# A change to a kernel

A Trainium2 kernel in Tile. Each change is traced through the code before it is run; then its result is given, and at the end why.

## The inputs

From the reference program:

~~~python
D_MODEL = 1024
BATCH = 1
SEQ = 1024
DEPTH = 2
GRID_W = 64
CTX_LEN = 256
EPS = 1e-6
POOL_GROUPS = 4
POOL_WINDOWS = (2, 4, 8, 16)
POOL_WIDTH = D_MODEL // 4
POOL_GROUP_DIM = POOL_WIDTH // POOL_GROUPS
HEAD_DIM = 128
N_Q_HEADS = (D_MODEL - POOL_WIDTH) // HEAD_DIM
N_KV_HEADS = 2
ATT_WIDTH = N_Q_HEADS * HEAD_DIM
KV_WIDTH = N_KV_HEADS * HEAD_DIM
Q_BLOCK = 128
ROPE_THETA = 10000.0
ROPE_FREQS = HEAD_DIM // 4
EVEN_SPLITS = (POOL_WIDTH, 2 * POOL_WIDTH, 2 * POOL_WIDTH + ATT_WIDTH,
               2 * POOL_WIDTH + ATT_WIDTH + KV_WIDTH, 2 * POOL_WIDTH + ATT_WIDTH + 2 * KV_WIDTH)
EVEN_IN = 2 * POOL_WIDTH + 2 * ATT_WIDTH + 2 * KV_WIDTH
EVEN_MIX = POOL_WIDTH + ATT_WIDTH
HY_ORDER = 2
HY_WIDTH = 3 * D_MODEL // 4
HY_EMB = 33
HY_BANDS = (HY_EMB - 1) // 2
HY_HIDDEN = 64
HY_DECAY_TARGET = 1e-2
HY_FAST_DECAY = 0.3
HY_SLOW_DECAY = 1.5
FN_WIDTH = D_MODEL - HY_WIDTH
ODD_IN = (HY_ORDER + 2) * HY_WIDTH + 2 * FN_WIDTH
ODD_MIX = HY_WIDTH + FN_WIDTH
def setup_inputs(seed=0):
    out = dict(first_inputs(seed))
    for name, value in second_inputs(seed + 1).items():
        if name != "x":
            out[name + "_2"] = value
    return out
def setup_inputs(seed=0):
    import zlib
    import numpy as np
    out = dict(_drawn_inputs(seed))
    spreads = {}
    factors = {'ctx': 8.0,
     'c_ctx': 5.512,
     'b_mod': 5.807,
     'norm_g': 2.7,
     'pool_scale': 5.599,
     'q_norm_g': 8.0,
     'k_norm_g': 8.0,
     'hy_conv_b': 8.0,
     'hy_b1': 7.104,
     'hy_b2': 5.239,
     'hy_freq': 8.0,
     'ssm_a_re_2': 200.0,
     'ssm_a_im_2': 28.344,
     'ssm_log_dt_2': 30.288,
     'ssm_b_re_2': 39.384,
     'ssm_b_im_2': 39.648,
     'ssm_c_re_2': 39.376,
     'ssm_c_im_2': 39.736}
    for name, (base, spread) in spreads.items():
        noise = np.random.default_rng([zlib.crc32(name.encode()), seed]).standard_normal(out[name].shape)
        drawn = base * np.exp(spread * noise) if base else spread * noise
        out[name] = jnp.asarray(drawn.astype(out[name].dtype))
    for name, factor in factors.items():
        out[name] = (out[name] * factor).astype(out[name].dtype)
    return out
~~~

## The kernel

This version passes the check below. Parts that the changes do not touch are left out, as marked.

~~~python
import math
from contextlib import ExitStack
from itertools import chain
import numpy as np
import concourse.bass as bass
import concourse.tile as tile
from concourse import mybir
from concourse.masks import make_identity
F32 = mybir.dt.float32
F32R = mybir.dt.float32r
AF = mybir.ActivationFunctionType
ALU = mybir.AluOpType
# ... lines 13 to 15 left out
P = 128
D = 1024
KT = D // P
L = 1024
HB = 512
CTX = 256
NT = 40
NS = 5
# ... lines 24 to 27 left out
HALVES = (slice(0, HB), slice(HB, 2 * HB))
# ... lines 29 to 37 left out
class Work:
    def __init__(self, gen, rate=0.0):
        self.gen, self.rate, self.due = gen, rate, 0.0
    def go(self):
        self.due += self.rate
        while self.due >= 1.0:
            self.due -= 1.0
            next(self.gen, None)
    def drain(self):
        for _ in self.gen:
            pass
# ... lines 49 to 77 left out
class Core:
# ... lines 79 to 81 left out
        self.pool = ctx.enter_context(tc.tile_pool(name="sb", bufs=1))
        self.psum = ctx.enter_context(tc.tile_pool(name="ps", bufs=1, space=PSUM))
# ... lines 84 to 86 left out
        self.inv = self.c("inv", [P, 4])
# ... lines 88 to 100 left out
        for _ in range(n):
            self.go()
    def with_work(self, gen, fg, rate):
        w = Work(gen, rate)
        self.work.insert(0, w)
        fg()
        w.drain()
        self.work.remove(w)
    def lagged(self, tasks):
        use = None
        for product, nxt in tasks:
            ps = product()
            if use:
                use[0](use[1])
            use = (nxt, ps)
        use[0](use[1])
    def c(self, name, shape, dt=F32):
        return self.pool.tile(list(shape), dt, name=name, tag="c_" + name, bufs=1)
    def t(self, name, shape=(P, L), dt=F32):
        return self.pool.tile(list(shape), dt, name=name, tag="t", bufs=NT)
    def tr(self, name, shape=(P, L)):
        return self.t(name, shape, F32R)
    def s(self, name, shape, tag, bufs, dt=F32):
        return self.pool.tile(list(shape), dt, name=name, tag=tag, bufs=bufs)
    def scr(self, name, shape, dt=F32):
        return self.dram.tile(list(shape), dt, name=name, tag="d_" + name, bufs=1)
    def psB(self, name="pB", shape=(P, L)):
        return self.psum.tile(list(shape), F32, name=name, tag="B", bufs=2)
    def psb(self, name="pb", shape=(P, HB)):
        return self.psum.tile(list(shape), F32, name=name, tag="b", bufs=4)
    def v(self, name, i=0, n=1):
        o = VOFF[name] + i
        return self.vec[:, o:o + n]
    def weights(self, src, shape, big=False):
# ... lines 135 to 146 left out
        ps = [self.psB("pf4") for _ in range(2)]
# ... lines 148 to 154 left out
    def mm3(self, ps, lh, ll, rh, rl, first, last):
        mm = self.nc.tensor.matmul
        mm(ps, lh, rh, start=first, stop=False)
        mm(ps, lh, rl, start=False, stop=False)
        mm(ps, ll, rh, start=False, stop=last)
    def gemm(self, ps, w, acts, cols, order=None):
# ... lines 161 to 168 left out
        self.nc.vector.tensor_tensor(l, src, h.bitcast(F32), op=ALU.subtract)
    def colsum(self, ps, acc, n, which, col0=0):
        for j in range(n):
            self.nc.tensor.matmul(ps[:, col0 + j:col0 + j + 1], acc[:, j * P:(j + 1) * P],
                                  self.inv[:, which:which + 1], start=True, stop=True)
# ... lines 174 to 192 left out
    def rms_half(self, xs, acc, hv, gain, shift, outs, n=HB):
        nc = self.nc
        m = n // P
        pc = self.psb("pc")
# ... lines 197 to 266 left out
    def panel(self, src, acts, name="pB", w=None):
        w = w or self.weights(src, [P, KT, P])
        pB = self.psB(name)
        for hv in HALVES:
            self.gemm(pB[:, hv], w, acts, hv)
        return pB
# ... lines 273 to 281 left out
        for _ in range(3):
# ... lines 283 to 293 left out
        hs = [(self.tr("hh"), self.tr("hl")) for _ in range(KT)]
# ... lines 295 to 302 left out
    def pool_windows(self, i, pv):
# ... lines 304 to 311 left out
        add = lambda o, x, y: nc.vector.tensor_tensor(o, x, y, op=ALU.add)
# ... lines 313 to 323 left out
        for r, win in zip((slice(0, 64), slice(64, 128)), wins):
            nc.vector.scalar_tensor_tensor(dt[r], win[r, 8:8 + L], self.poolc[r, i:i + 1], u[r, 8:8 + L],
                                           op0=ALU.mult, op1=ALU.subtract)
            for e, t0 in ((0, 0), (8, L - 8)):
# ... lines 328 to 330 left out
                nc.vector.tensor_tensor(dt[r, t0:t0 + 8], et[r], u[r, 8 + t0:16 + t0], op=ALU.subtract)
        return dt
    def pool_mix(self, i, dt, sg):
        nc = self.nc
        for hv in HALVES:
            pw = self.psb("pw")
            nc.tensor.matmul(pw, self.poolw[:, i], dt[:, hv], start=True, stop=True)
            nc.vector.scalar_tensor_tensor(sg[:, hv], pw, self.v("pool_scale", i), sg[:, hv],
                                           op0=ALU.mult, op1=ALU.mult)
        nc.gpsimd.dma_start(self.y_d[i], sg)
    def rope(self, qg, out):
        nc = self.nc
        rt = self.t("rt")
        for hv in HALVES:
            pr = self.psb("prot")
            nc.tensor.matmul(pr, self.rotT, qg[:, hv], start=True, stop=True)
# ... lines 347 to 358 stand in the diff
        wsrc = d["w_ev"]
        self.rp_c, self.rp_s = self.t("rp_c"), self.t("rp_s")
        nc.sync.dma_start(self.rp_c, d["rope"][0])
        nc.sync.dma_start(self.rp_s, d["rope"][1])
        self.bg_d = self.scr("bg_d", [6, P, L])
        self.q_d = self.scr("q_d", [6, 2, P, L])
        self.y_d = self.scr("y_d", [5, P, L])
        w2 = [self.weights(wsrc[14 + h], [P, KT, P]) for h in range(2)]
# ... lines 367 to 372 left out
        kc = self.tr("kc", (P, 2, 2, CTX))
        vH = [self.tr("vH", (P, 4, CTX)) for _ in range(2)]
        vL = [self.tr("vL", (P, 4, CTX)) for _ in range(2)]
        vC = self.tr("vC", (P, 2, 2, CTX))
        def gate(h):
            def use(pg):
                sg = self.t("bg")
                nc.scalar.activation(sg, pg, AF.Silu)
# ... lines 381 to 414 stand in the diff
                    pr = self.psb("pkr")
                    self.bcast(pr, r[:, 4 * i:4 * i + 4], 4)
                    nc.vector.tensor_tensor(kr[:, hv], kr[:, hv], pr, op=ALU.mult)
                self.split(kr, kh, kl)
                pr = self.psb("pkr")
                self.bcast(pr, r2, 2)
                nc.vector.tensor_tensor(kc2, kc2, pr[:, :CTX], op=ALU.mult)
                self.split(kc2, kc[:, kv, 0], kc[:, kv, 1])
                ks.append((kh, kl, kc[:, kv, 0], kc[:, kv, 1]))
            return product, use
        ws = []
        def value(j):
            def product():
                if not ws:
                    ws.extend(self.weights(d["w_ev_v"][i], [P, 4, CTX]) for i in range(2))
                pv = self.psb("pv")
                for i in range(2):
                    tt = 2 * j + i
                    acts = hs if tt < 8 else hc
                    cols = slice((tt % 8) * P, (tt % 8 + 1) * P)
                    for k in range(KT):
                        h, l = acts[k]
                        wh, wl = ws[k // 4]
                        self.mm3(pv[:, i * CTX:(i + 1) * CTX], h[:, cols], l[:, cols],
                                 wh[:, k % 4], wl[:, k % 4], k == 0, k == KT - 1)
                        if k % 2:
                            self.go()
                return pv
            def use(pv):
                if j < 4:
                    s2 = slice((2 * j) % 4, (2 * j) % 4 + 2)
                    self.split(pv, vH[j // 2][:, s2], vL[j // 2][:, s2])
                else:
                    self.split(pv, vC[:, 0], vC[:, 1])
            return product, use
        pooled = {}
        def pool_value(i):
            def use(pa):
                pooled[i] = self.pool_windows(i, pa)
            return (lambda: self.panel(wsrc[i], hs, "pav")), use
        def pool_gate(i):
            def use(pg):
                sg = self.t("sg")
                nc.scalar.activation(sg, pg, AF.Silu)
                self.pool_mix(i, pooled[i], sg)
# ... lines 460 to 465 left out
    def ev_attn(self, ks, vs, scls):
# ... lines 467 to 477 left out
        def scores(h, pr, es):
            qh, ql, scl, _ = heads[h]
            kh, kl, kch, kcl = ks[h // 3]
            pc = self.psb("psc")
            for i in range(2):
# ... lines 483 to 490 left out
                st = self.s("st", [P, 8], "st", 6)
                sq = scl[:, qt:qt + 1]
# ... lines 493 to 506 left out
        def output(h, pr, es):
            dc = slice((h // 3) * P, (h // 3 + 1) * P)
            pts = {}
            def weights_t(g):
                pt = self.psb("pt")
                for j in range(2):
                    kt = 2 * g + j
                    for i in range(2):
                        ec, em = es[i]
                        src = ec[:, kt * P:(kt + 1) * P] if kt < 2 else em[:, (kt - 2) * P:(kt - 1) * P]
# ... lines 517 to 521 left out
            def product(g):
                pT = pts.pop(g)
                for j in range(2):
                    kt = 2 * g + j
                    if kt < 2:
                        vh, vl = vC[:, 0, kt, dc], vC[:, 1, kt, dc]
                    else:
                        tt = kt - 2
                        vh, vl = vH[tt // 4][:, tt % 4, dc], vL[tt // 4][:, tt % 4, dc]
                    c2 = slice(j * CTX, (j + 1) * CTX)
                    self.mm3(po[:, :CTX], vh, vl, pT[:, 0, c2], pT[:, 1, c2], kt == 0, kt == 9)
# ... lines 533 to 557 left out
        units = [(h, pr) for h in range(6) for pr in range(4)]
        head(0)
        es = []
        for _ in scores(*units[0], es):
# ... lines 562 to 587 left out
    def out_proj(self, wsrc, acts, evac, order=None, first_half=None, res=None):
# ... lines 589 to 612 left out
    def hy_filters(self):
# ... lines 614 to 624 left out
        ts, stt = nc.vector.tensor_scalar, nc.vector.scalar_tensor_tensor
# ... lines 626 to 629 left out
        src = None
        for li in range(2):
            a, y = self.s("ha", [P, HB], "s2", NS), self.s("hn", [P, HB], "s2", NS)
            pb = self.psb("ph")
# ... lines 634 to 645 left out
            src = self.s("hd", [P, HB], "s2", NS)
# ... lines 647 to 650 left out
        hs = self.tr("hs", (P, 2, HB))
# ... lines 652 to 661 left out
    def cpair(self, out, a, b, sg):
        tt = self.nc.vector.tensor_tensor
        o = out.rearrange("p x c n -> p (x c) n")
        ends, mid = o[:, 0::3], o[:, 2:0:-1]
        bs = b[:, ::-1]
        tt(ends if sg > 0 else mid, a, bs, op=ALU.subtract)
        tt(mid if sg > 0 else ends, a, bs, op=ALU.add)
    def dft8(self, x, sg, sl):
        nc = self.nc
        tt, stt = nc.vector.tensor_tensor, nc.vector.scalar_tensor_tensor
        sh = (P, 4, 2, P)
        r = math.sqrt(0.5)
        S, Dd = self.t("fS", sh), self.t("fD", sh)
        nxt = x(0)
        yield None
        for j in range(2):
            a, b = nxt
            tt(S[:, sl[j]], a, b, op=ALU.add)
            tt(Dd[:, sl[j]], a, b, op=ALU.subtract)
            if j == 0:
                nxt = x(1)
            yield None
        TU = self.t("fT", sh)
        tt(TU[:, 0:2], S[:, 0:2], S[:, 2:4], op=ALU.add)
        tt(TU[:, 2:4], S[:, 0:2], S[:, 2:4], op=ALU.subtract)
        X = self.t("fX", sh)
        tt(X[:, 0], TU[:, 0], TU[:, 1], op=ALU.add)
        tt(X[:, 1], TU[:, 0], TU[:, 1], op=ALU.subtract)
        self.cpair(X[:, 2:4], TU[:, 2], TU[:, 3], sg)
        yield 0, X
        yield None
        Q = self.s("fQ", [P, 2, 2, P], "s2", NS)
        tt(Q[:, 0], Dd[:, 1], Dd[:, 3], op=ALU.subtract)
        tt(Q[:, 1], Dd[:, 1], Dd[:, 3], op=ALU.add)
        A = self.t("fA", sh)
        self.cpair(A[:, 0:2], Dd[:, 0], Dd[:, 2], sg)
        self.cpair(A[:, 2:4], Q[:, 0], Q[:, 1], sg)
        X = self.t("fX", sh)
        stt(X[:, 0:2], A[:, 2:4], r, A[:, 0:2], op0=ALU.mult, op1=ALU.add)
        stt(X[:, 2:4], A[:, 2:4], -r, A[:, 0:2], op0=ALU.mult, op1=ALU.add)
        yield 1, X
    T2 = ((0, 4, 2, 6), (1, 7, 5, 3))
# ... lines 704 to 710 stand in the diff
        self.khat = self.scr("khat", [3, 2, 2, 2, P, 4, 2, P])
# ... lines 712 to 718 stand in the diff
            self.split(w[:64], w3[0][:64], w3[1][:64])
            nc.gpsimd.dma_start(w3[0][64:].bitcast(F32), w3[0][:64].bitcast(F32))
# ... lines 721 to 732 stand in the diff
        tt = v.tensor_tensor
        mm = nc.tensor.matmul
        hsr = self.hs2.rearrange("p (a b) -> p b a", b=8)
        cs = slice((2 * o + ct) * CTX, (2 * o + ct + 1) * CTX)
        hk = [self.t("hk", (P, 4, 2, P)) for _ in range(2)]
        h = lambda n: hk[n // 4][:, n % 4]
        acc = self.s("hacc", [P, HB], "s2", NS)
        def taps(n):
            pb = self.psb("pf")
            for i in range(2):
                ob = pb[:, i * CTX:(i + 1) * CTX]
                mm(ob, hsr[:, n + i], w3[0][:, cs], start=True, stop=False)
                mm(ob, hsr[:64, n + i], w3[1][:64, cs], start=False, stop=True)
# ... lines 746 to 748 left out
        for n in range(0, 8, 2):
# ... lines 750 to 753 left out
            dc = dec[n // 4][:, n % 4:n % 4 + 2, ct * P:(ct + 1) * P].unsqueeze(2).to_broadcast([P, 2, 2, P])
            tt(hv, pb.rearrange("p (n d c) -> p n d c", n=2, d=2), dc, op=ALU.mult)
            ab = acc if n == 0 else self.s("hab", [P, HB], "s2", NS)
            nc.scalar.activation(ab, hv.rearrange("p n d c -> p (n d c)"), AF.Abs)
# ... lines 758 to 768 stand in the diff
        col = 6 + 6 * o + 2 * g + ct
        v.tensor_scalar(self.hyw[:, :, col], self.hyw[:, :, col], rn[:, 0:1], None, op0=ALU.mult)
        tt(self.hyb[:, col:col + 1], self.hyb[:, col:col + 1], rn[:, 0:1], op=ALU.mult)
        yield
        pr = self.psb("pl1r")
        mm(pr[:1, :P], rn[:, 1:2], self.ident, start=True, stop=True)
        row = self.s("hrow", [1, P], "s1", 5)
# ... lines 776 to 782 stand in the diff
            for base in (2 * j, 2 * j + 4):
                pb = self.psb("pk")
                p4 = pb.rearrange("p (n c k) -> p n c k", n=2, c=2)
                for i in range(2):
                    m = base + i
                    w = (8 - m) % 8
                    for c, (t0, t1) in enumerate(((fc, fc), (fn, fs))):
                        mm(p4[:, i, c], t0[:, m], h(m)[:, 0], start=True, stop=False)
                        mm(p4[:, i, c], t1[:, w], h(w)[:, 1], start=False, stop=True)
                out.append(p4)
            ev = self.evac(out[1].rearrange("p n c k -> p (n c k)"))
            return out[0], ev.rearrange("p (n c k) -> p n c k", n=2, c=2)
        for r in self.dft8(x, -1, (slice(0, 2), slice(2, 4))):
            if r is not None:
                nc.gpsimd.dma_start(self.khat[g, ct, o, r[0]], r[1])
            yield
    def od_norm(self, xs, acc):
        hs = [(self.tr("hh"), self.tr("hl")) for _ in range(KT)]
# ... lines 801 to 803 left out
    def modulation1(self):
        d = self.d
        self.gate0 = self.c("gate0", [P, KT])
        yield from self.mod_cols(d["w_mod0"], 2, 16, self.gate0)
# ... lines 808 to 810 left out
        for th in range(3):
            yield from self.mod_cols(d["w_mod1"], th, 24 + 8 * th, mod[:, 8 * th:8 * th + 8])
# ... lines 813 to 815 left out
    def conv3(self, ti, pu):
        nc = self.nc
        c0 = self.t("cv")
        nc.scalar.activation(c0, pu, AF.Identity, bias=self.hyb[:, ti:ti + 1], scale=self.hyw[:, 1, ti:ti + 1])
        stt = nc.vector.scalar_tensor_tensor
# ... lines 821 to 829 stand in the diff
            pb = self.psb("ptn")
            for j, t2 in enumerate(order):
                nc.tensor.transpose(pb[:, j * P:(j + 1) * P], cr[:, t2], self.ident)
            nc.scalar.copy(n[:, 4 * i:4 * i + 4], pb.rearrange("p (a b) -> p a b", a=4))
        self.nat[c, part] = n
    def hy_gate(self, c, halves):
        sg = self.nat[c, 3] = self.t("hsg")
        n = L // len(halves)
        for i, pg in enumerate(halves):
            self.nc.scalar.activation(sg[:, i * n:(i + 1) * n], pg, AF.Silu)
# ... lines 840 to 851 stand in the diff
        g, ct = divmod(c, 2)
# ... lines 853 to 889 stand in the diff
            for r in self.dft8(xi, 1, (slice(0, 4, 2), slice(1, 4, 2))):
                if r is not None:
                    i, B = r
                    pb = self.psb("py")
                    for j, t2 in enumerate(self.T2[i]):
                        cs = slice(j * P, (j + 1) * P)
                        mm(pb[:, cs], ic[:, t2], B[:, j, 0], start=True, stop=False)
                        mm(pb[:, cs], isn[:, t2], B[:, j, 1], start=False, stop=True)
                    yield
                    dst = nat[o + 1][:, 4 * i:4 * i + 4]
                    tt(dst, dst, pb.rearrange("p (a b) -> p a b", a=4), op=ALU.mult)
                yield
        z, sg = nat[2], nat[3]
        yield
        sr = sg.rearrange("p (a b) -> p b a", b=8)
        for i in range(2):
            pb = self.psb("ptb")
            for j in range(4):
                nc.tensor.transpose(pb[:, j * P:(j + 1) * P], z[:, self.POS[2 * j + i]], self.ident)
            tt(sr[:, i::2], sr[:, i::2], pb.rearrange("p (a b) -> p a b", a=4), op=ALU.mult)
        if c < 4:
            nc.gpsimd.dma_start(self.y_d[c], sg)
        else:
            y[c] = self.tr("yh"), self.tr("yl")
            self.split(sg, *y[c])
        yield
    def fourier(self, hs, y):
# ... lines 917 to 923 left out
        for i in range(2):
            u = self.t("fu")
            nc.scalar.copy(u, self.panel(w[24 + i], hs, "pfu"))
            us.append(u)
        gates = []
        for m in range(2):
            pg = self.panel(w[26 + m], hs, "pfg")
            sg = self.t("fsg")
# ... lines 932 to 942 left out
        pq = [self.t("fpq", (P, 2, HB)) for _ in range(4)]
        for tt_ in range(8):
# ... lines 945 to 947 left out
            nc.scalar.copy(pq[tt_ // 2][:, tt_ % 2], pb)
# ... lines 949 to 951 left out
        for tt_ in range(8):
            cs = self.t("fcs", (P, 2, HB))
            nc.sync.dma_start(cs, d["fn_cs"][tt_])
            src = pq[tt_ // 2][:, tt_ % 2]
            for m in range(2):
                nc.tensor.matmul(pC[:, m], src[:, m * P:(m + 1) * P], cs[:, 0], start=tt_ == 0, stop=tt_ == 7)
                nc.tensor.matmul(pS[:, m], src[:, CTX + m * P:CTX + (m + 1) * P], cs[:, 1],
                                 start=tt_ == 0, stop=tt_ == 7)
            self.steps(5)
        for m in range(2):
            yd = self.t("yd")
            sS = self.s("fS5", [P, HB], "s2", NS)
            nc.scalar.copy(sS, pS[:, m])
            nc.vector.tensor_tensor(yd[:, :HB], pC[:, m], sS, op=ALU.subtract)
            nc.vector.tensor_tensor(yd[:, L - 1:HB:-1], pC[:, m, 1:], sS[:, 1:], op=ALU.add)
            pn = self.psb("pny")
            for tt_ in range(8):
                src = pq[tt_ // 2][:, tt_ % 2]
                nc.tensor.matmul(pn[:, :1], src[:, m * P:(m + 1) * P], self.altc, start=tt_ == 0, stop=tt_ == 7)
            nc.scalar.copy(yd[:, HB:HB + 1], pn[:, :1])
            nc.vector.tensor_tensor(yd, yd, gates[m], op=ALU.mult)
            y[6 + m] = self.tr("yh"), self.tr("yl")
# ... lines 974 to 980 stand in the diff
        y = [None] * KT
# ... lines 982 to 989 stand in the diff
        self.with_work(self.hy_conv(5, y), lambda: self.fourier(hs, y), 0.25)
        for i in range(4):
            t = self.t("yr")
            nc.sync.dma_start(t, self.y_d[i])
            y[i] = self.tr("yh"), self.tr("yl")
            self.split(t, *y[i])
        return y
    def od_out(self, y, x1_d):
# ... lines 998 to 1004 left out
        self.xf_d = self.scr("xf_d", [D, L])
        norm = self.final_norm(xs, acc)
        self.out_proj(d["w_odo"], y, evac, (0, 1, 2, 3, 4, 6, 7, 5), Work(norm(0), 0.25),
# ... lines 1008 to 1012 left out
        for _ in norm(1):
            pass
    def cmul(self, o_re, o_im, a_re, a_im, b_re, b_im, tmp, conj=False):
        tt = self.nc.vector.tensor_tensor
        tt(o_re, a_re, b_re, op=ALU.mult)
        tt(tmp, a_im, b_im, op=ALU.mult)
        tt(o_re, o_re, tmp, op=ALU.add if conj else ALU.subtract)
        tt(o_im, a_im, b_re, op=ALU.mult)
        tt(tmp, a_re, b_im, op=ALU.mult)
        tt(o_im, o_im, tmp, op=ALU.subtract if conj else ALU.add)
    def s5_prep(self):
        nc, d = self.nc, self.d
        v = nc.vector
        ts, tt, stt = v.tensor_scalar, v.tensor_tensor, v.scalar_tensor_tensor
# ... lines 1027 to 1055 left out
        tt(ang, lre, dt, op=ALU.mult)
        exp(ang, mag)
        tt(ang, lim, dt, op=ALU.mult)
        yield
        n, q, r, r2, sn, cn, A, B, cs_, sn_ = (new() for _ in range(10))
# ... lines 1061 to 1068 left out
        tt(q, q, n, op=ALU.add)
        tt(r2, r, r, op=ALU.mult)
        horner(r2, [1.0 / 362880, -1.0 / 5040, 1.0 / 120, -1.0 / 6], sn)
        stt(sn, sn, 1.0, r, op0=ALU.add, op1=ALU.mult)
        horner(r2, [1.0 / 40320, -1.0 / 720, 1.0 / 24, -0.5], cn)
        ts(cn, cn, 1.0, None, op0=ALU.add)
        tt(A, q, q, op=ALU.mult)
        ts(A, A, 4.0, None, op0=ALU.is_equal)
        ts(B, q, 0.0, None, op0=ALU.is_equal)
        tt(A, B, A, op=ALU.subtract)
        ts(B, q, -1.0, None, op0=ALU.is_equal)
        ts(q, q, 1.0, None, op0=ALU.is_equal)
        tt(B, q, B, op=ALU.subtract)
        tmp = new()
        tt(cs_, cn, A, op=ALU.mult)
        tt(tmp, sn, B, op=ALU.mult)
        tt(cs_, cs_, tmp, op=ALU.subtract)
        tt(sn_, sn, A, op=ALU.mult)
        tt(tmp, cn, B, op=ALU.mult)
        tt(sn_, sn_, tmp, op=ALU.add)
# ... lines 1089 to 1100 left out
        tt(den, lre, lre, op=ALU.mult)
        tt(tmp, lim, lim, op=ALU.mult)
        tt(den, den, tmp, op=ALU.add)
# ... lines 1104 to 1111 left out
        tb = self.t("s5tb", (P, 32, 16))
# ... lines 1113 to 1116 left out
        tt(tmp, mag, mag, op=ALU.mult)
        tt(tmp, tmp, tmp, op=ALU.mult)
        tt(self.s5r, tmp, tmp, op=ALU.mult)
# ... lines 1120 to 1141 left out
    def s5_batch_prep(self, q):
        nc, d = self.nc, self.d
        tt = nc.vector.tensor_tensor
        lp, bb, up = self.s5
        pr = slice(4 * q, 4 * q + 4)
        sh = [P, 4, 8, 16]
# ... lines 1148 to 1156 left out
        E = self.t("s5E", (P, 8, 2, 64))
# ... lines 1158 to 1189 left out
        ph = self.t("s5ph", (P, 2, 4, P))
# ... lines 1191 to 1200 left out
    def final_norm(self, xs, acc):
# ... lines 1202 to 1204 left out
        def half(hi):
            hv = HALVES[hi]
            pc = self.psb("pc")
# ... lines 1208 to 1226 left out
        for n, sh, src in (("E", (P, 8, 2, 64), self.e_d[b]), ("ph", (P, 2, 4, P), self.p_d[b]),
                           ("D", (P, 8, P), self.m_d[b]), ("Co", (P, 2, 4, P), self.c_d[b])):
            ts[n] = self.t("s5" + n, sh)
            self.nc.sync.dma_start(ts[n], src)
    def u_tile(self, b):
        U = self.U[b] = self.t("s5U", (P, 8, P))
# ... lines 1233 to 1236 left out
    def s5_main(self):
        nc, d = self.nc, self.d
        y_d = self.scr("s5y", [8, 8, 16, 8, P])
        hs = []
        st = self.s5t
        def states(b):
            ts = st[b]
            E, U, ph = ts["E"], self.U[b], ts["ph"]
# ... lines 1245 to 1263 left out
        def outputs(b):
            ts = st[b]
            U, Dm, Co, S = self.U.pop(b), ts["D"], ts["Co"], ts["S"]
            Y = self.t("s5Y", (P, 8, P))
# ... lines 1268 to 1318 left out
    def s5_glu(self, hs, p0):
        nc, d = self.nc, self.d
        zs = []
        for m in range(KT):
            pg = self.panel(d["w_glu"][8 + m], hs, "pgg") if m else p0[0]
            sg = self.t("gsg")
# ... lines 1325 to 1331 left out
    def mix_out(self, wsrc, acts, res_d, norm, perm=False):
        nc = self.nc
        xs = [self.t("r") for _ in range(KT)]
        s1, s2 = self.t("rs1"), self.t("rs2")
        def evac(m, hv, pb):
            src = res_d[m * P:(m + 1) * P]
            if perm:
                xr = self.s("xr", [P, HB], "s2", NS)
                c0 = 64 if hv.start == 0 else 0
# ... lines 1341 to 1348 left out
        norm.st = xs, s1, s2
        self.out_proj(wsrc, acts, evac, None, Work(norm.half(0), 0.25),
                      None if perm else [(xs[m], res_d[m * P:(m + 1) * P]) for m in range(KT)])
        for _ in norm.half(1):
            pass
    def stats(self, m, hv, xs, s1, s2):
        tt = self.nc.vector.tensor_tensor
# ... lines 1356 to 1360 left out
    def ln_half(self, st, hv, g, b, emit):
        nc = self.nc
        xs, s1, s2 = st
        pc = self.psb("pc")
# ... lines 1365 to 1382 left out
    def sums(self, q, xs):
        tt = self.nc.vector.tensor_tensor
        T = [[] for _ in range(4)]
        A, B = HALVES
        for k in range(KT // 2):
            x1, x2 = xs[k], xs[k + 4]
            f = [self.s("ts", [P, HB], "s2", NS) for _ in range(2)]
            srcs = ((x1[:, B], x1[:, A]), (x2[:, B], f[0]), (x2[:, B], x1[:, B]), (x2[:, A], f[1]))
            for i, (u, w) in enumerate(srcs):
                o = f[i] if i < 2 else self.s("ts", [P, HB], "s2", NS)
                tt(o, u, w, op=ALU.subtract)
                hl = self.tr("tq", (P, 2, HB))
                self.split(o, hl[:, 0], hl[:, 1])
                T[i].append((hl[:, 0], hl[:, 1]))
        return dict(b11=q[0][:4], b21=q[0][4:], b22=q[1][4:], t1=T[0], t2=T[1], t3=T[2], t4=T[3])
    def seven(self, wa, wb, ops, raw, res, use):
        nc = self.nc
        tt = nc.vector.tensor_tensor
# ... lines 1401 to 1405 left out
        add = lambda o, u, v: tt(o, u, v, op=ALU.add)
# ... lines 1407 to 1414 left out
        def product(ps, hl, b):
            for k, (h, l) in enumerate(ops[b]):
                self.mm3(ps, hl[:, 0, k], hl[:, 1, k], h, l, k == 0, k == H - 1)
            return ps
# ... lines 1419 to 1424 left out
        s2 = less(s1, a11)
# ... lines 1426 to 1439 left out
        p4 = product(self.psb("p4"), weights(a22), "t4")
        add(u[1][0], u[1][0], p4)
        use(1, 0)
    def ffn(self, pre, norm, wgu, wdn, hid):
        nc = self.nc
        tt = nc.vector.tensor_tensor
        q, res_d = pre.q, pre.res_d
        ps, (pg1, pu1) = self.first4([wgu[j] for j in (0, FFN_KT, 1, FFN_KT + 1)],
                                     [(a, slice(0, HB)) for a in q])
        pg0, pu0 = ([p[:, hv] for hv in HALVES] for p in ps)
        for j, (pg, pu) in enumerate(((pg0, pu0), (pg1, pu1))):
            sg = self.t("fsg")
# ... lines 1452 to 1457 left out
        for j in range(2, FFN_KT, 2):
            sg = [self.t("fsg") for _ in range(2)]
# ... lines 1460 to 1471 left out
        s1, s2 = self.t("rs1"), self.t("rs2")
        norm.st = xs, s1, s2
# ... lines 1474 to 1512 left out
        for _ in norm.half(1):
            pass
    def sb_v(self, quad, hs, tiles=range(4)):
# ... lines 1516 to 1518 left out
        for j in tiles:
# ... lines 1520 to 1530 left out
            p4 = pv.rearrange("p (t n e) -> p t n e", t=2, n=4)
# ... lines 1532 to 1539 left out
        for hv, pq in zip(HALVES, halves):
# ... lines 1541 to 1549 left out
    def sb_k(self, halves):
        nc = self.nc
        kh, kl = self.tr("skh"), self.tr("skl")
        for hv, pk in zip(HALVES, halves):
# ... lines 1554 to 1572 left out
        for src, use in ((w[i], self.sb_q), (w[8 + i], self.sb_k)):
# ... lines 1574 to 1653 left out
        for _ in wgen:
# ... lines 1655 to 1659 left out
    def sb_mix(self, hs):
# ... lines 1661 to 1681 left out
        units = [(i, e, j) for i in range(KT) for e in range(2) for j in range(4)]
        W = []
        for _ in self.sb_weights(qk[0], 0, 0, W):
# ... lines 1685 to 1731 left out
def host(inp):
# ... lines 1733 to 1743 left out
    src = dict(norm_g=cols(f["norm_g"]), b_mod=cols(f["b_mod"]), q_norm_g=cols(f["q_norm_g"]),
# ... lines 1745 to 1756 left out
    inv = np.float32(10000.0) ** (-np.arange(32, dtype=np.float32) / np.float32(32))
    rp = np.zeros((2, P, L), np.float32)
    for ax, idx in ((0, t // 64), (1, t % 64)):
        ang = (idx.astype(np.float32)[None, :] * inv[:, None]).astype(np.float64)
        for hf in range(2):
            sl = slice(ax * 64 + hf * 32, ax * 64 + hf * 32 + 32)
            rp[0, sl], rp[1, sl] = np.cos(ang), np.sin(ang)
    a["rope"] = rp
    pc = np.zeros((P, 34), np.float32)
    for g, w in enumerate((2, 4, 8, 16)):
        i, r = g // 2, slice((g % 2) * 64, (g % 2) * 64 + 64)
        pc[r, i] = 1.0 / w
        cnt = np.clip(t + w // 2, 0, L) - np.clip(t - w // 2, 0, L)
        pc[r, 2 + 16 * i:10 + 16 * i] = 1.0 / cnt[:8]
        pc[r, 10 + 16 * i:18 + 16 * i] = 1.0 / cnt[-8:]
    a["pool_c"] = pc
    pw = np.zeros((P, 2, P), np.float32)
    for g in range(4):
        i, r = g // 2, slice((g % 2) * 64, (g % 2) * 64 + 64)
# ... lines 1776 to 1780 left out
    lin = np.linspace(0.0, 1.0, L, dtype=f32)
    wv = f32(2.0 * math.pi) * np.arange(L, dtype=f32) / f32(L)
    fv = np.linspace(1e-4, 15, 16, dtype=f32)
    ang = (fv[:, None] * wv[None, :]).astype(np.float64)
    a["hy_emb"] = np.concatenate([lin[None], np.cos(ang), -np.sin(ang)], axis=0)
    a["hy_w1"], a["hy_w2"], a["hy_skip"] = f["hy_w1"], f["hy_w2"], f["hy_skip"]
    a["hy_v"] = np.stack([f["hy_b1"][0], f["hy_b2"][0], f["hy_freq"][0]], axis=1)
    a["hy_w3"] = f["hy_w3"][0].reshape(64, 2, 2, 3, 2, 128).transpose(0, 3, 1, 4, 2, 5).reshape(64, 3, 1024)
    dl = np.linspace(math.log(1e-2) / 1.5, math.log(1e-2) / 0.3, 768, dtype=f32)
    dec = np.exp((-lin[:, None] * np.abs(dl)[None, :]).astype(np.float64))
    a["hy_decay"] = dec.reshape(P, 8, 3, 256).transpose(2, 0, 1, 3)
    n1, n2, k1 = np.arange(P)[:, None, None], np.arange(8)[None, :, None], np.arange(P)[None, None, :]
    ph = 2 * math.pi * (((8 * n1 + n2) * (4 * k1 + 1)) % 4096) / 4096
# ... lines 1794 to 1799 stand in the diff
    pt = 2 * math.pi * ((np.arange(L)[:, None] * np.arange(HB)[None, :]) % L) / L
    a["fn_cs"] = np.stack([np.cos(pt), np.sin(pt)], axis=1).reshape(8, P, 2, HB) / 512
    a["alt_c"] = (1.0 - 2.0 * (np.arange(P) % 2))[:, None] / 512
    pair = lambda x: x.reshape(32, P, *x.shape[2:]).swapaxes(0, 1)
    g2 = lambda n: f[n + "_2"][0]
    a["s5_a"] = np.stack([pair(g2("ssm_a_re")), pair(g2("ssm_a_im")),
                          pair(np.repeat(g2("ssm_log_dt")[:, None], 64, axis=1))], axis=1)
    a["s5_b"] = np.stack([pair(g2("ssm_b_re")), pair(g2("ssm_b_im"))], axis=1)
    cs = [g2(n).transpose(0, 2, 1) for n in ("ssm_c_re", "ssm_c_im")]
    a["s5_c"] = np.stack([pair(c) for c in cs], axis=1)
# ... lines 1810 to 1823 left out
    r = np.arange(P)
    a["sb_mask"] = np.where(r[None, :] <= r[:, None], -1e30, 0.0)
    return {k: np.ascontiguousarray(v, dtype=np.float32) for k, v in a.items()}
def build(tc, d, out):
# ... lines 1828 to 1834 stand in the diff
        ks, vs, scls = K.ev_in(hs, hc)
        K.hy.drain()
        K.side.drain()
        K.side = Work(K.s5_prep(), 0.25)
        K.work = [K.side]
        y = K.ev_attn(ks, vs, scls)
        x1_d = K.scr("x1_d", [KT, P, L])
        K.side.rate = 0.14
        xs, acc = K.ev_out(y, x1_d)
        hs = K.od_norm(xs, acc)
        K.side.rate = 0.03
        y = K.od_mix(hs)
        K.side.rate = 0.1
        K.od_out(y, x1_d)
        K.work = []
        K.block2(out)
def kernel(**inputs):
    import concourse.bacc as _bacc
    from concourse.bass_utils import run_bass_kernel_spmd as _run
    arrays = host(inputs)
    nc = _bacc.Bacc("TRN2", target_bir_lowering=False, num_devices=1)
    d = {n: nc.dram_tensor(n, a.shape, F32, kind="ExternalInput").ap() for n, a in arrays.items()}
    out = nc.dram_tensor("out", (D, L), F32, kind="ExternalOutput").ap()
# ... lines 1858 to 1861 left out
~~~

## The check

Each version is built for the chip and then run in the instruction-level simulator with its race detector on. The run must end, and the outputs must be finite and agree with the reference within bounds. A version can fail by a data race, a semaphore race, a deadlock, NaN or inf, wrong values, a read of memory that it has not written, or a refusal by the build. The simulator fills memory that was never written with NaN and refuses most reads of bytes that still belong to an earlier tile. Tile gives a tile its slot at its first write; tiles of one tag take their slots in the order in which the code first writes them, while other ready work may be reordered; a deadlock over slots is found when the kernel is built.

## Change 1, to the kernel above

~~~diff
--- before.py
+++ after.py
@@ -347,12 +347,13 @@
             nc.vector.tensor_tensor(rt[:, hv], pr, self.rp_s[:, hv], op=ALU.mult)
         nc.vector.tensor_tensor(out, qg, self.rp_c, op=ALU.mult)
         nc.vector.tensor_tensor(out, out, rt, op=ALU.add)
-    def head_scale(self, src, n, which):
-        nc = self.nc
+    def square(self, src, n):
         sq = self.t("hsq")
-        nc.scalar.activation(sq[:, :n], src, AF.Square)
+        self.nc.scalar.activation(sq[:, :n], src, AF.Square)
+        return sq
+    def head_scale(self, sq, n):
         pc = self.psb("pcq")
-        self.colsum(pc, sq, n // P, which)
+        self.colsum(pc, sq, n // P, 1)
         return self.rsqrt(pc[:, :n // P], n // P, EPS)
     def ev_in(self, hs, hc):
         nc, d = self.nc, self.d
@@ -381,34 +382,42 @@
                 nc.gpsimd.dma_start(self.bg_d[h], sg)
             return (lambda: self.panel(wsrc[14 + h], hs, "pbg")), use
         def query(h):
-            def use(pq):
-                r = self.head_scale(pq, L, 1)
+            def product():
+                pq = self.panel(wsrc[4 + h], hs, "pq")
+                sq = self.square(pq, L)
+                qg = self.t("qg")
+                nc.scalar.activation(qg, pq, AF.Identity, scale=self.v("q_norm_g"))
+                return sq, qg
+            def use(ps):
+                sq, qg = ps
+                r = self.head_scale(sq, L)
                 scl = self.c(f"qscl{h}", [P, 8])
                 nc.vector.tensor_scalar(scl, r[:, :8], P ** -0.5, None, op0=ALU.mult)
                 scls.append(scl)
-                qg = self.t("qg")
-                nc.scalar.activation(qg, pq, AF.Identity, scale=self.v("q_norm_g"))
                 self.rope(qg, qg)
                 qh, ql = self.tr("qh"), self.tr("ql")
                 self.split(qg, qh, ql)
                 nc.gpsimd.dma_start(self.q_d[h, 0], qh.bitcast(F32))
                 nc.gpsimd.dma_start(self.q_d[h, 1], ql.bitcast(F32))
-            return (lambda: self.panel(wsrc[4 + h], hs, "pq")), use
+            return product, use
         def key(kv):
             def product():
                 w = self.weights(wsrc[10 + kv], [P, KT, P])
                 pck = self.psb("pck")
                 self.gemm(pck[:, :CTX], w, hc, slice(0, CTX))
-                return pck, self.panel(None, hs, "pk", w=w)
-            def use(ps):
-                pck, pk = ps
-                r2 = self.head_scale(pck[:, :CTX], CTX, 1)
+                sq2 = self.square(pck[:, :CTX], CTX)
                 kc2 = self.s("ckg", [P, CTX], "s1", 5)
                 nc.scalar.activation(kc2, pck[:, :CTX], AF.Identity, scale=self.v("k_norm_g"))
-                kh, kl = self.tr("kh"), self.tr("kl")
-                r = self.head_scale(pk, L, 1)
+                pk = self.panel(None, hs, "pk", w=w)
+                sq = self.square(pk, L)
                 kg = self.t("kg")
                 nc.scalar.activation(kg, pk, AF.Identity, scale=self.v("k_norm_g"))
+                return sq2, kc2, sq, kg
+            def use(ps):
+                sq2, kc2, sq, kg = ps
+                r2 = self.head_scale(sq2, CTX)
+                kh, kl = self.tr("kh"), self.tr("kl")
+                r = self.head_scale(sq, L)
                 kr = self.t("kr")
                 self.rope(kg, kr)
                 for i, hv in enumerate(HALVES):
@@ -704,7 +713,8 @@
     POS = {t: 4 * i + j for i, o in enumerate(T2) for j, t in enumerate(o)}
     def dft_tables(self, names):
         for n in names:
-            self.dft[n] = self.t(n, (P, 8, P))
+            k = self.d["dft_" + n].shape[1]
+            self.dft[n] = self.t(n, (P, k, P))
             self.nc.sync.dma_start(self.dft[n], self.d["dft_" + n])
     def hy_prep(self):
         nc, d = self.nc, self.d
@@ -712,7 +722,8 @@
         yield from self.hy_filters()
         self.dft = {}
         self.dft_tables(("fcos", "fnsin", "fsin"))
-        for g in range(3):
+        tables = {}
+        def load(g):
             w = self.t("w3")
             nc.sync.dma_start(w[:64], d["hy_w3"][:, g])
             w3 = self.tr("w3h"), self.tr("w3l")
@@ -721,12 +732,18 @@
             dec = [self.t("dec", (P, 4, CTX)) for _ in range(2)]
             for i in range(2):
                 nc.sync.dma_start(dec[i], d["hy_decay"][g][:, 4 * i:4 * i + 4])
-            yield
-            for o in range(2):
+            tables[g] = w3, dec
+        units = [(g, o, ct) for g in range(3) for o in range(2) for ct in range(2)]
+        load(0)
+        yield
+        skip = None
+        for n, (g, o, ct) in enumerate(units):
+            if n % 4 == 3 and g < 2:
+                load(g + 1)
+            if ct == 0:
                 skip = self.s("skip", [1, CTX], "s1", 5)
                 nc.sync.dma_start(skip, d["hy_skip"][:, o, g * CTX:(g + 1) * CTX])
-                for ct in range(2):
-                    yield from self.hy_spectrum(g, o, ct, w3, dec, skip[:, ct * P:(ct + 1) * P])
+            yield from self.hy_spectrum(g, o, ct, *tables[g], skip[:, ct * P:(ct + 1) * P])
     def hy_spectrum(self, g, o, ct, w3, dec, skip):
         nc = self.nc
         v = nc.vector
@@ -758,11 +775,13 @@
             if n:
                 tt(acc, acc, ab, op=ALU.add)
             yield
-        yield
+        for _ in range(5):
+            yield
         l1 = self.psb("pl1")
         for j in range(4):
             mm(l1[:, 0:1], acc[:, j * P:(j + 1) * P], self.inv[:, 2:3], start=j == 0, stop=j == 3)
-        yield
+        for _ in range(1):
+            yield
         rn = self.s("rn", [P, 2], "st", 6)
         v.tensor_scalar(rn[:, 1:2], l1[:, 0:1], EPS, None, op0=ALU.add)
         v.reciprocal(rn[:, 0:1], rn[:, 1:2])
@@ -776,7 +795,8 @@
         tt(row, pr[:1, :P], skip, op=ALU.mult)
         tt(hk[0][:1, 0, 0], hk[0][:1, 0, 0], row, op=ALU.add)
         v.memset(hk[0][:1, 0, 1], 0.0)
-        yield
+        for _ in range(1):
+            yield
         fc, fn, fs = self.dft["fcos"], self.dft["fnsin"], self.dft["fsin"]
         def x(j):
             out = []
@@ -821,9 +841,8 @@
         stt(c0[:, 1:], pu[:, :L - 1], self.hyw[:, 0, ti:ti + 1], c0[:, 1:], op0=ALU.mult, op1=ALU.add)
         stt(c0[:, :L - 1], pu[:, 1:], self.hyw[:, 2, ti:ti + 1], c0[:, :L - 1], op0=ALU.mult, op1=ALU.add)
         return c0
-    def hy_natural(self, c, part, pu):
-        nc = self.nc
-        c0 = self.conv3(6 * part + c, pu)
+    def hy_natural(self, c, part, c0):
+        nc = self.nc
         cr = c0.rearrange("p (a b) -> p b a", b=8)
         n = self.t("nat", (P, 8, P))
         for i, order in enumerate(self.T2):
@@ -840,12 +859,13 @@
     def hy_panels(self, c, hs, parts=(0, 1, 2, 3)):
         w = self.d["w_od"]
         def task(part):
-            def use(ps):
+            def product():
+                pu = self.panel(w[6 * part + c], hs, "pu")
+                return self.conv3(6 * part + c, pu) if part < 3 else self.hy_gate(c, [pu])
+            def use(c0):
                 if part < 3:
-                    self.hy_natural(c, part, ps)
-                else:
-                    self.hy_gate(c, [ps])
-            return (lambda: self.panel(w[6 * part + c], hs, "pu")), use
+                    self.hy_natural(c, part, c0)
+            return product, use
         return [task(p) for p in parts]
     def hy_conv(self, c, y):
         nc = self.nc
@@ -853,37 +873,72 @@
         v = nc.vector
         tt = v.tensor_tensor
         mm = nc.tensor.matmul
-        fc, fn, ic, isn = (self.dft[n] for n in ("fcos", "fnsin", "icos", "insin"))
+        fc, fn, ic, isn, tn, tx = (self.dft[n] for n in ("fcos", "fnsin", "icos", "insin", "neg", "inv"))
+        ty = self.dft["inr"]
+        stt = v.scalar_tensor_tensor
+        sh, r = (P, 4, 2, P), math.sqrt(0.5)
+        inverse = {0: ((ic[:, 0], 0, 0), (isn[:, 0], 0, 1), (ic[:, 0], 1, 0), (isn[:, 0], 1, 1)),
+                   4: ((ic[:, 4], 0, 0), (isn[:, 4], 0, 1), (tx[:, 0], 1, 0), (tx[:, 1], 1, 1)),
+                   2: ((ic[:, 2], 2, 0), (isn[:, 2], 2, 1), (tx[:, 2], 3, 1), (isn[:, 2], 3, 0)),
+                   6: ((ic[:, 6], 2, 0), (isn[:, 6], 2, 1), (ic[:, 6], 3, 1), (tx[:, 3], 3, 0))}
+        for j, t2 in enumerate(self.T2[1]):
+            inverse[t2] = ((ic[:, t2], j % 2, 0), (isn[:, t2], j % 2, 1), (ty[:, 2 * j], 2 + j % 2, 0),
+                           (ty[:, 2 * j + 1], 2 + j % 2, 1))
         nat = [self.nat.pop((c, p)) for p in range(4)]
         for o in range(2):
             z = nat[o]
             kh = [self.t("kh", (P, 4, 2, P)) for _ in range(2)]
             for i in range(2):
                 nc.sync.dma_start(kh[i], self.khat[g, ct, o, i])
-            def x(j):
+            def sums(neg):
                 out = []
-                for base in (2 * j, 2 * j + 4):
+                for base in (0, 2):
                     pb = self.psb("pz")
                     p4 = pb.rearrange("p (n c k) -> p n c k", n=2, c=2)
                     for i in range(2):
                         m = base + i
-                        mm(p4[:, i, 0], fc[:, m], z[:, self.POS[m]], start=True, stop=True)
-                        mm(p4[:, i, 1], fn[:, m], z[:, self.POS[m]], start=True, stop=True)
+                        for q, tb in enumerate((fc, fn)):
+                            t4 = tn[:, 4 * q + m] if neg else tb[:, m + 4]
+                            mm(p4[:, i, q], tb[:, m], z[:, self.POS[m]], start=True, stop=False)
+                            mm(p4[:, i, q], t4, z[:, self.POS[m + 4]], start=False, stop=True)
                     out.append(p4)
                 ev = self.evac(out[1].rearrange("p n c k -> p (n c k)"))
                 return out[0], ev.rearrange("p (n c k) -> p n c k", n=2, c=2)
-            Y = []
-            for r in self.dft8(x, -1, (slice(0, 2), slice(2, 4))):
-                if r is not None:
-                    i, X = r
-                    kb = lambda q: kh[i][:, :, q:q + 1].to_broadcast([P, 4, 2, P])
-                    m2 = self.t("m2", (P, 4, 2, P))
-                    tt(m2, X, kb(1), op=ALU.mult)
-                    tt(X, X, kb(0), op=ALU.mult)
-                    tt(X[:, :, 0], X[:, :, 0], m2[:, :, 1], op=ALU.subtract)
-                    tt(X[:, :, 1], X[:, :, 1], m2[:, :, 0], op=ALU.add)
-                    Y.append(X)
-                yield
+            def filtered(i, X):
+                kb = lambda q: kh[i][:, :, q:q + 1].to_broadcast([P, 4, 2, P])
+                m2 = self.t("m2", sh)
+                tt(m2, X, kb(1), op=ALU.mult)
+                tt(X, X, kb(0), op=ALU.mult)
+                tt(X[:, :, 0], X[:, :, 0], m2[:, :, 1], op=ALU.subtract)
+                tt(X[:, :, 1], X[:, :, 1], m2[:, :, 0], op=ALU.add)
+                return X
+            sa, sb = sums(False)
+            yield
+            TU = self.t("fT", sh)
+            tt(TU[:, 0:2], sa, sb, op=ALU.add)
+            tt(TU[:, 2:4], sa, sb, op=ALU.subtract)
+            da, db = sums(True)
+            yield
+            X = self.t("fX", sh)
+            tt(X[:, 0], TU[:, 0], TU[:, 1], op=ALU.add)
+            tt(X[:, 1], TU[:, 0], TU[:, 1], op=ALU.subtract)
+            self.cpair(X[:, 2:4], TU[:, 2], TU[:, 3], -1)
+            yield
+            Q = self.s("fQ", [P, 2, 2, P], "s2", NS)
+            tt(Q[:, 0], da[:, 1], db[:, 1], op=ALU.subtract)
+            tt(Q[:, 1], da[:, 1], db[:, 1], op=ALU.add)
+            A = self.t("fA", sh)
+            self.cpair(A[:, 0:2], da[:, 0], db[:, 0], -1)
+            yield
+            Y = [filtered(0, X)]
+            yield
+            self.cpair(A[:, 2:4], Q[:, 0], Q[:, 1], -1)
+            X = self.t("fX", sh)
+            stt(X[:, 0:2], A[:, 2:4], r, A[:, 0:2], op0=ALU.mult, op1=ALU.add)
+            stt(X[:, 2:4], A[:, 2:4], -r, A[:, 0:2], op0=ALU.mult, op1=ALU.add)
+            yield
+            Y.append(filtered(1, X))
+            yield
             def xi(j):
                 q = Y[j]
                 return (q[:, 0::3], q[:, 2:0:-1]) if j else (q[:, 0::2], q[:, 1::2])
@@ -974,7 +1029,7 @@
             self.split(yd, *y[6 + m])
     def od_mix(self, hs):
         nc, d = self.nc, self.d
-        self.dft_tables(("fcos", "fnsin", "icos", "insin"))
+        self.dft_tables(("fcos", "fnsin", "icos", "insin", "neg", "inv", "inr"))
         self.altc = self.c("altc", [P, 1])
         nc.sync.dma_start(self.altc, d["alt_c"])
         self.nat = {}
@@ -982,8 +1037,8 @@
         ps, gates = self.first4([d["w_od"][i] for i in (0, 6, 18, 19)], [(hs, hv) for hv in HALVES])
         for c in range(2):
             self.hy_gate(c, gates[c])
-        self.lagged([(lambda: ps[0], lambda pu: self.hy_natural(0, 0, pu)),
-                     (lambda: ps[1], lambda pu: self.hy_natural(0, 1, pu))] + self.hy_panels(0, hs, (2,)))
+        self.lagged([(lambda: self.conv3(0, ps[0]), lambda c0: self.hy_natural(0, 0, c0)),
+                     (lambda: self.conv3(6, ps[1]), lambda c0: self.hy_natural(0, 1, c0))] + self.hy_panels(0, hs, (2,)))
         for c in range(5):
             parts = (0, 1, 2) if c == 0 else (0, 1, 2, 3)
             self.with_work(self.hy_conv(c, y), lambda: self.lagged(self.hy_panels(c + 1, hs, parts)), 0.4)
@@ -1794,6 +1849,11 @@
     a["dft_fcos"], a["dft_fsin"], a["dft_fnsin"] = np.cos(ph), np.sin(ph), -np.sin(ph)
     a["dft_icos"] = np.cos(ph).transpose(2, 1, 0) / 1024
     a["dft_insin"] = -np.sin(ph).transpose(2, 1, 0) / 1024
+    a["dft_neg"] = np.concatenate([-np.cos(ph)[:, 4:], np.sin(ph)[:, 4:]], axis=1)
+    ic, isn = a["dft_icos"], a["dft_insin"]
+    a["dft_inv"] = np.stack([-ic[:, 4], -isn[:, 4], -ic[:, 2], -isn[:, 6]], axis=1)
+    r = math.sqrt(0.5)
+    a["dft_inr"] = np.stack([sg * r * x[:, t2] for t2, sg in ((1, 1), (7, 1), (5, -1), (3, -1)) for x in (ic, isn)], axis=1)
     a["fn_w"] = f["fn_w"][0].reshape(2, P, 256).transpose(1, 0, 2)
     pd = 2 * math.pi * ((np.arange(256)[:, None] * np.arange(256)[None, :]) % 256) / 256
     a["fn_cd"] = np.concatenate([np.cos(pd), np.sin(pd)], axis=1).reshape(2, P, 512).transpose(1, 0, 2)
@@ -1828,7 +1888,7 @@
     with ExitStack() as ctx:
         K = Core(tc, ctx, d)
         K.load_consts()
-        K.hy = Work(K.hy_prep(), 0.62)
+        K.hy = Work(K.hy_prep(), 0.76)
         hs, hc = K.ev_norm()
         K.side = Work(K.modulation1(), 0.1)
         K.work = [K.hy, K.side]
~~~

### Trace

1. Hunks in order.
   - `square` is split from `head_scale` (tag `t`, psb `pcq`).
   - `query` and `key` evacuate `pq`, `pck` and `pk` inside `product` (tags `t`, `s1`, psum `B`/`b`).
   - `dft_tables` takes its middle size from DRAM.
   - `hy_prep` flattens into 12 units with `load(g + 1)` early (tag `t`: `w3`, `w3h`, `w3l`, two `dec`).
   - `hy_spectrum` gets extra yields.
   - `hy_natural` receives the conv3 result, and `hy_panels` and `od_mix` follow.
   - `hy_conv`'s forward transform is rewritten (psb `pz`, `fT`, `fX`, `fA`, `fQ`).
   - Tables `neg`, `inv` and `inr` are added on device and host.
   - The rate goes from 0.62 to 0.76.

2. `query`. `product` runs the panel into a `B` tile, then `sq = self.square(pq, L)` and `qg` from the same `pq`. Both are ScalarE reads of PSUM into SBUF tiles. `use(ps)` unpacks two values, as returned. `colsum(pc, sq, n // P, 1)` uses column 1 of `inv`, the value both old callers passed. The `B` tile now dies before the next product, so pressure on the 2 `B` slots falls. The cost is two `t` tiles held over one lag.

3. `key`. `pck` is written over `[:CTX]`, and `sq2` and `kc2` read exactly that range. `square` writes `sq[:, :256]`, and `head_scale(sq2, CTX)` reads columns 0 to 255 (j = 0, 1). Nothing unwritten is read. Return order `sq2, kc2, sq, kg` matches the unpacking. Could `s1`, with 5 slots, fill? With two keys adjacent, two `kc2` are live. `skip` adds one, and `row` lives inside one generator segment without a yield. That is four among the printed users. Users in the left-out `bcast` and `rsqrt` are not visible, so this stays a small open risk.

4. `hy_prep`. Units are n = 0..11.
   - n=0: `tables[0]` comes from `load(0)`, and ct=0 loads `skip`.
   - n=3: (0,1,1), 3 % 4 == 3 and g=0, so `load(1)` runs before the spectrum, and `*tables[0]` still passes the old tiles. `skip` is the one from n=2 for o=1.
   - n=4: (1,0,0) reads `tables[1]`.
   - n=7: `load(2)`. n=11: `g < 2` is false.
   - `*tables[g]` expands to `w3, dec`, matching the signature `(g, o, ct, w3, dec, skip)`.

   Each table is written before its first reader.

5. Does the early load jam tag `t` (40 slots)? At n=3 it holds four extra tiles (`w3h`, `w3l`, two `dec`) plus `w` briefly. The old tiles are last read in that same unit, by `taps` and the `dc` multiply at its start, before dft8's `fS`, `fD`, `fT`. So the extra four overlap the tap phase, when the transform tiles are absent. A full total needs `ev_norm`'s `hc` tiles and the tag of `weights`, both left out. No total can be formed, so a slot deadlock remains possible but unshown.

6. Extra yields in `hy_spectrum`: `acc` (`s2`) is held over five yields instead of one. It is still a single tile, with 4 other slots. `l1` is still held over one yield, since `range(1)` gives one.

7. `hy_panels` and `od_mix`. For part 3 `product` returns None from `hy_gate`. `lagged` stores `use = (nxt, ps)`, a non-empty tuple, so `if use` holds, and `use(None)` does nothing for part 3. `self.nat[c, 3]` is set earlier than before and is popped only by the later conv. Initial tasks are `conv3(0, ps[0])` and `conv3(6, ps[1])`. The old calls gave 6*0+0 and 6*1+0, the same indices. Gates 0 and 1 come from `first4`, and parts for panel 1 omit 3. The key set is complete.

8. Forward transform, first half. The old `x` gave blocks 0,1 and 4,5, then 2,3 and 6,7, and S[m] = x[m]+x[m+4]. Now `sums(False)` adds two matmuls per region: base 0 gives S[0], S[1] and base 2 gives S[2], S[3]. So `TU[:, 0:2] = sa + sb` equals the old S[0:2]+S[2:4].

9. Difference half. `t4 = tn[:, 4 * q + m]`. The host concatenates -cos at blocks 4..7 (indices 0..3) and +sin at blocks 4..7 (indices 4..7). For q=1, `tb` is `fnsin` = -sin, and +sin is its negative. For m=3, q=1 the index is 7, the last. So da = D[0:2] and db = D[2:4].

10. PSUM flags. Each region `p4[:, i, q]` is 128 fp32. Four regions fill one 2 KiB bank. Each group is start=True then start=False back to back, and the next group's start comes after. The Trainium skill's PSUM page says a first matmul clears bits, not data, over the bank, and that only an open group is harmed. Here none is open, and matmuls complete in program order.

11. DVE operands. `tt(TU.., sa, sb)`: `sa` is PSUM, while `sb` is the result of `evac`, an SBUF copy as the old code used it. `Q` reads `da[:, 1]` (PSUM) and `db[:, 1]` (SBUF). `cpair(A[:, 0:2], da[:, 0], db[:, 0], -1)` likewise has one PSUM input. At most one PSUM tensor input per VectorE instruction holds everywhere. Shapes: `da[:, 0]` is [P,2,P], and `ends` of the four flattened rows is rows 0 and 3, [P,2,P].

12. Butterfly equality. Q = D1∓D3 = `da[:, 1]`, `db[:, 1]`. A[0:2] comes from D0 and D2. A[2:4] from Q, and X = A[0:2] ± r·A[2:4], as in dft8 with sg=-1. `filtered(i, X)` repeats the old multiply with `kh[i]`. The in-place order is kept: `m2` is computed from X before X is overwritten.

13. Live ranges. `da`'s bank is held over two yields; one `b` slot of 4. `sa` is consumed before `sums(True)` allocates, so the generator never holds two across a yield. `db` sits in one small slot, and `Q` is held over two yields after `db` dies. Printed `s2` users of that phase add only `fS5`. No count reaches 5.

14. Is `inverse` used? The inverse loop still reads `for r in self.dft8(xi, 1, ...)` with `ic` and `isn`. `inverse`, `tx` and `ty` only form slices: `tx[:, 3]` is within 4 blocks, `ty[:, 7]` within 8. `inv` and `inr` receive one DMA and no reader. A release depends on a tile's accessors, so each slot returns after that DMA. An unread write cannot give NaN in an output.

15. Tag `t` in `od_mix`. `hs` 16, dft 4 plus `neg` = 5, conv `nat` 4, new `nat` up to 4, and up to 2 `cv` (one more than before). Conv scratch: formerly `kh`×2, `fD`, `fX`, `m2` = 5; now `kh`×2, `fX`, `fA`, `m2` = 5. The total is 36 at the very worst, and `nat[0]` dies once its first forward pass is done. The net rise is two. s5_prep's share and any weight tiles in this tag are left out, so 40 is not shown to be exceeded.

16. Host. `ph` is [P,8,P], so `dft_neg` is [P,8,P]; `dft_inv` stacks four [P,P] on axis 1; `dft_inr` stacks eight. `k = ...shape[1]` gives 8, 4, 8. The later `r = np.arange(P)` rebinds `r` after its use.

17. Weighing. Arithmetic, indices, operand rules and write-before-read all close. The riskiest access is the difference sum through `tn`, closed by `np.concatenate([-np.cos(ph)[:, 4:], np.sin(ph)[:, 4:]], axis=1)`. What remains is slot pressure in `t` and `s1`, with deadlock as the only plausible failure. The forecast is a pass.

Verdict before the run: it passes the check (chance of passing: 80 in 100).

### Result

The version was refused by the build.

~~~text
AssertionError: assertion failed: is_int_or_float(scalar) || scalar_sbuf_psum
  line 1044, in od_mix: self.with_work(self.hy_conv(c, y), lambda: self.lagged(self.hy_panels(c + 1, hs, parts)), 0.4)
  line 107, in with_work: w.drain()
  line 47, in drain: for _ in self.gen:
  line 937, in hy_conv: stt(X[:, 0:2], A[:, 2:4], r, A[:, 0:2], op0=ALU.mult, op1=ALU.add)
~~~

## Trying a fix

The message says that the scalar of `stt(X[:, 0:2], A[:, 2:4], r, A[:, 0:2], ...)` in `hy_conv` is neither a number nor an SBUF or PSUM operand. The change binds `r` to `math.sqrt(0.5)` once, in `sh, r = (P, 4, 2, P), math.sqrt(0.5)`, ahead of `for o in range(2)`. At o=0 the forward transform reads the float. The inverse loop then runs `for r in self.dft8(xi, 1, ...)` in the same function and takes that name. The last thing `dft8` yields is `1, X`, so at o=1 `r` is a tuple. Step 12 checked only the formula. A repair must leave the float intact in both passes. Renaming the loop's variable does so at the place of the collision. `host` also binds `r` twice, but reads the root before `r = np.arange(P)`, and `hy_spectrum` keeps no root in `r`.

~~~diff
--- before.py
+++ after.py
@@ -943,7 +943,7 @@
                 q = Y[j]
                 return (q[:, 0::3], q[:, 2:0:-1]) if j else (q[:, 0::2], q[:, 1::2])
-            for r in self.dft8(xi, 1, (slice(0, 4, 2), slice(1, 4, 2))):
-                if r is not None:
-                    i, B = r
+            for part in self.dft8(xi, 1, (slice(0, 4, 2), slice(1, 4, 2))):
+                if part is not None:
+                    i, B = part
                     pb = self.psb("py")
                     for j, t2 in enumerate(self.T2[i]):
~~~

Nothing else printed in `hy_conv` binds `r` or reads `part`, so both `stt` calls get the float at o=0 and o=1. The patch adds no tile and no instruction. The refusal came while the code was still being traced, so a slot deadlock in tag `t` or `s1` could still lie behind it; left-out tiles prevent a full total. The butterflies and table indices recount correctly, so a pass is likelier than not. Chance of passing: 77 in 100.

The patched version passed the check.

The run bears out the collision on `r`, and it shows no slot deadlock in the simulated build; the patched version was not run on a chip. The patch cures the fault for the check and gives up nothing of the change. Renaming the root at its binding and in both `stt` calls would also serve. "`host` also binds `r` twice" is false: the two `i, r = g // 2, slice(...)` loops bind it as well, before the root.

## Why change 1 failed

The deciding rule is ordinary Python scope: a `for` target is a local of the whole function, generator or not, and keeps its last value after the loop. The builder's assertion only shows the result.

Before the change `hy_conv` looped with the same target but held no scalar of that name; the 0.707 factor lived inside `dft8`, in its own scope. Moving the forward butterfly inline removed that protection.

On a chip. The build refuses this version, so no program exists and nothing reaches a chip.

The trace in hindsight. Step 12 went wrong: "X = A[0:2] ± r·A[2:4], as in dft8 with sg=-1". It compared the formula and did not follow the value of `r` through both trips of `for o in range(2)`.

Step 14 quoted the culprit itself, `for r in self.dft8(xi, 1, ...)`, but asked only whether `inverse` was used. Step 11 counted PSUM tensor inputs and did not test the scalar operand of `stt`. Step 16 did check a rebinding of `r`, in `host`, but not the one in `hy_conv`. Step 17's claim that operand rules all close is therefore false. Step 6 counted only the yields between the tap loop and `l1`: `acc` is first written at n=0 and is held over the loop's own yields as well, which did not decide the result. The slot deadlock that it kept as the only plausible failure did not occur in the patched version.

To carry over. When a change moves a helper's code inline, list the local names it brings and check each against every other loop target and assignment of the function that can run between its binding and a later read. Where the code stands in a loop, run the second trip by hand with the values the first trip leaves.
